# A change to a kernel

A Trainium2 kernel in raw Bass. Each change is traced through the code before it is run; then its result is given, and at the end why.

## The inputs

From the reference program:

~~~python
D_MODEL = 1024
BATCH = 1
SEQ = 512
DEPTH = 1
N_META = 16
HEAD_DIM = 64
SB_HEADS = D_MODEL // (2 * HEAD_DIM)
RW_HEADS = D_MODEL // (2 * HEAD_DIM)
SB_WIDTH = SB_HEADS * HEAD_DIM
RW_WIDTH = RW_HEADS * HEAD_DIM
DECAY_LORA = 64
AAA_LORA = 64
GATE_LORA = 128
RW_SHIFT_WIDTH = 3 * RW_WIDTH + DECAY_LORA + AAA_LORA + GATE_LORA
P_IN = 3 * SB_WIDTH + RW_SHIFT_WIDTH + 2 * D_MODEL
D_FF = -(-8 * D_MODEL // (3 * 256)) * 256
Q_BLOCK = 128
RMS_EPS = 1e-6
GN_EPS = 64e-5
kernel_name = 'hybrid_stickbreak_rwkv7_block'
_drawn_inputs = setup_inputs
def setup_inputs(seed: int = 0) -> dict:
    key = jax.random.key(seed)
    ks = jax.random.split(key, 26)
    nrm = lambda k, shape, s: jax.random.normal(k, shape, jnp.float32) * s
    L = DEPTH
    return {
        'x': nrm(ks[0], (BATCH, SEQ, D_MODEL), 1.0),
        'meta_tokens': nrm(ks[1], (N_META, D_MODEL), 1.0),
        'norm_mix_pre': 1.0 + nrm(ks[2], (L, D_MODEL), 0.05),
        'norm_mix_post': 1.0 + nrm(ks[3], (L, D_MODEL), 0.05),
        'w_in': nrm(ks[4], (L, D_MODEL, P_IN), D_MODEL ** -0.5),
        'rw_shift_mu': jax.random.uniform(ks[5], (L, RW_SHIFT_WIDTH), jnp.float32),
        'rw_decay_up': nrm(ks[6], (L, DECAY_LORA, RW_WIDTH), 0.5 * DECAY_LORA ** -0.5),
        'rw_decay_base': jax.random.uniform(ks[7], (L, RW_WIDTH), jnp.float32, -6.0, -1.0),
        'rw_aaa_up': nrm(ks[8], (L, AAA_LORA, RW_WIDTH), AAA_LORA ** -0.5),
        'rw_aaa_base': nrm(ks[9], (L, RW_WIDTH), 0.1),
        'rw_gate_up': nrm(ks[10], (L, GATE_LORA, RW_WIDTH), GATE_LORA ** -0.5),
        'rw_k_k': 0.85 + nrm(ks[11], (L, RW_WIDTH), 0.1),
        'rw_k_a': 1.0 + nrm(ks[12], (L, RW_WIDTH), 0.1),
        'rw_r_k': nrm(ks[13], (L, RW_HEADS, HEAD_DIM), 0.1),
        'rw_ln_gain': 1.0 + nrm(ks[14], (L, RW_WIDTH), 0.05),
        'rw_ln_bias': nrm(ks[15], (L, RW_WIDTH), 0.02),
        'w_branch_sb': nrm(ks[16], (L, SB_WIDTH, D_MODEL), SB_WIDTH ** -0.5),
        'w_branch_rw': nrm(ks[17], (L, RW_WIDTH, D_MODEL), RW_WIDTH ** -0.5),
        'w_out': nrm(ks[18], (L, D_MODEL, D_MODEL), D_MODEL ** -0.5),
        'norm_ffn_pre': 1.0 + nrm(ks[19], (L, D_MODEL), 0.05),
        'norm_ffn_post': 1.0 + nrm(ks[20], (L, D_MODEL), 0.05),
        'w_ffn_gate': nrm(ks[21], (L, D_MODEL, D_FF), D_MODEL ** -0.5),
        'w_ffn_up': nrm(ks[22], (L, D_MODEL, D_FF), D_MODEL ** -0.5),
        'w_ffn_down': nrm(ks[23], (L, D_FF, D_MODEL), D_FF ** -0.5),
    }
def setup_inputs(seed=0):
    import zlib
    import numpy as np
    out = dict(_drawn_inputs(seed))
    spreads = {}
    factors = {'rw_decay_up': 5.002, 'rw_aaa_base': 2.815, 'rw_ln_bias': 5.548}
    for name, (base, spread) in spreads.items():
        noise = np.random.default_rng([zlib.crc32(name.encode()), seed]).standard_normal(out[name].shape)
        drawn = base * np.exp(spread * noise) if base else spread * noise
        out[name] = __import__('jax').numpy.asarray(drawn.astype(out[name].dtype))
    for name, factor in factors.items():
        out[name] = (out[name] * factor).astype(out[name].dtype)
    return out
~~~

## The kernel

This version passes the check below. Parts that the changes do not touch are left out, as marked.

~~~python
from contextlib import ExitStack
import concourse.bass as bass
from concourse import mybir
F32 = mybir.dt.float32
F32R = mybir.dt.float32r
U8 = mybir.dt.uint8
ALU = mybir.AluOpType
ACT = mybir.ActivationFunctionType
P = 128
D = 1024
SEQ = 512
META = 16
T = META + SEQ
# ... lines 14 to 17 left out
C = 64
# ... lines 19 to 24 left out
QB = SEQ // P
# ... lines 26 to 34 left out
K_ID, K_TRI, K_CTRI, K_TM, K_BLK, K_LT, K_LE, K_IST, K_CEN, K_RST = 0, 128, 256, 384, 512, 640, 704, 768, 832, 896
NK = K_RST + T
NB = LEVELS * C
RAW = 4
SPL = 2
BLOCKS = (4, 0, 1, 2, 3)
# ... lines 41 to 52 left out
U_FFN = U_OUT + KT
# ... lines 54 to 56 left out
assert U_FFN % SPL == 0 and 2 * FT % RAW == 0 and RAW % SPL == 0
# ... lines 58 to 62 left out
POST_ITEMS = {"lb": ([], [], [], ["lb0", "lb1", "lb2", "lb3"]),
# ... lines 64 to 68 left out
              "out": ([], [], ["out0", "out1"], []), "round": ([], ["hi0", "hi1"], [], ["lo0", "lo1"])}
# ... lines 70 to 82 left out
def tail_steps(lists):
    return [f"{s}{t - i}" for t in range(QB + len(lists) - 1) for i, steps in enumerate(lists)
            if 0 <= t - i < QB for s in steps]
# ... lines 86 to 90 left out
TAIL_FFN = ["silu", "act", "hi", "lo"]
# ... lines 92 to 95 left out
def after(steps, n, step):
    return n * len(steps) + steps.index(step) + 1
LAST_C = NC_ - 1
FIRST_LEVELS = META.bit_length() - 1
KINDS = {"i": "inv", "s": "seq", "a": "att", "h": "sum", "m": "meta", "g": "gate", "u": "unit"}
def order(text):
    return [(KINDS[t[0]], int(t[1:t.index(".")]), t[t.index(".") + 1:]) for t in text.split()]
def signals(steps):
# ... lines 104 to 122 stand in the diff
h0.ln0 i0.xt2 i0.w3 h0.w1 g1.hi a1.z2 h1.exp1 i0.xt3 i0.w4 a1.z1 h1.ln1 h0.w0 i0.xt4 i0.w5 h1.exp0 h1.ln0 g2.hi
a1.z0 s0.sa h1.w1 i1.w1 i1.xt0 h2.exp1 h2.ln1 g3.hi h1.w0 i1.w2 i1.xt1 h2.exp0 h2.ln0 s1.kh s1.bh a0.wm i1.xt2
i1.w3 h2.w1 g4.hi s1.z i1.w4 s1.sa i1.xt3 h3.exp1 h3.ln1 a0.o s1.out i1.w5 i1.xt4 h2.w0 h3.exp0 s2.kh s2.bh
a2.z2 h3.ln0 s2.z i2.xt0 s2.sa i2.w1 a2.z1 h3.w1 s2.out i2.w2 i2.xt1 h4.exp1 h3.w0 h4.ln1 i2.w3 s3.bh s3.kh
i2.xt2 a2.z0 m1.exp h4.exp0 s3.z a1.wm h4.ln0 s3.sa m1.ln i2.w4 i2.xt3 s3.out g5.hi a1.o h4.w1 i2.xt4 i2.w5
h5.exp1 s4.bh s4.kh a3.z2 h5.ln1 s4.z h4.w0 s4.sa a3.z1 i3.xt0 i3.w1 s4.out h5.exp0 h5.ln0 i3.xt1 i3.w2 a3.z0
s5.kh s5.bh h5.w1 g6.hi s5.z h6.exp1 i3.xt2 s5.sa i3.w3 h6.ln1 h5.w0 s5.out h6.exp0 i3.w4 i3.xt3 a2.wm h6.ln0
g7.hi s6.kh s6.bh i3.xt4 i3.w5 h6.w1 s6.z s6.sa i4.xt0 i4.w1 h7.exp1 s6.out h6.w0 h7.ln1 i4.w2 i4.xt1 h7.exp0
g8.hi s7.kh s7.bh h7.ln0 s7.z i4.xt2 i4.w3 s7.sa h7.w1 g9.hi s7.out i4.xt3 i4.w4 h7.w0 a3.wm a2.o i4.xt4 i4.w5
s8.z a3.o s8.sa s8.out
# ... lines 133 to 151 stand in the diff
a2.m2 a2.m3 a2.m1 s3.bh s3.kh a2.m0 s4.bh s4.kh i3.ident a3.m3 a3.m2 a3.m1 s5.kh s5.bh a3.m0 s6.bh s6.kh
i4.ident s7.kh s7.bh
""")
MIX_PE, MIX_ACT, MIX_DVE, MIX_POOL = (signals(t) for t in (ORDER_PE, ORDER_ACT, ORDER_DVE, ORDER_POOL))
def upto(steps, kind, n, step):
    return steps.index((kind, n, step)) + 1
def last_of(steps, kind, n, names):
    return max(upto(steps, kind, n, t) for t in names)
def build(nc, x, meta, w_in, w_sb, w_rw, w_out, w_g, w_u, w_d, decay_up, aaa_up, gate_up,
          vecs, g_mix_pre, g_mix_post, g_ffn_pre, g_ffn_post, kf, kb, out):
    with ExitStack() as ctx:
        def sem(name):
            return ctx.enter_context(nc.semaphore(name))
        base = (nc.sbuf_base + 31) // 32 * 32
        end = nc.sbuf_usable_end
        cursor = [base]
        def sb(name, shape, dt=F32):
            size = 1
            for n in shape[1:]:
                size *= n
            size *= 1 if dt == U8 else 4
            t = nc.alloc_sbuf_tensor_at(name, shape, dt, offset=cursor[0])
            cursor[0] += (size + 31) // 32 * 32
            assert cursor[0] <= end, (name, cursor[0], end)
            return t
        raw = [sb(f"w_raw{i}", [P, 1024]) for i in range(RAW)]
# ... lines 178 to 181 left out
        consts_at = cursor[0]
        consts = sb("consts", [P, NK])
        bytes_ = sb("byte_masks", [P, NB], U8)
        vcol = sb("vec_cols", [P, NVEC + 4])
        small = sb("small", [P, 32])
        gup = sb("gate_up_w", [P, 512])
        ident = consts[:, K_ID:K_ID + P]
        blk = consts[:, K_BLK:K_BLK + P]
        st_lt = consts[:, K_LT:K_LT + C]
        st_id = consts[:, K_IST:K_IST + C]
        st_le = consts[:, K_LE:K_LE + C]
        reset = consts[:, K_RST:K_RST + T]
# ... lines 194 to 199 stand in the diff
        h_hi = sb("h_hi", [P, KT, T], F32R)
        h_lo = sb("h_lo", [P, KT, T], F32R)
        ffn_at = cursor[0]
        cursor[0] = ffn_at - 2 * KT * T * 4
        held_hi = [sb(f"wd_hi{i}", [P, 1024], F32R) for i in range(HELD - SPL)]
        held_lo = [sb(f"wd_lo{i}", [P, 1024], F32R) for i in range(HELD - SPL)]
        assert cursor[0] <= ffn_at
        cursor[0] = ffn_at
        qT = sb("qT", [P, PAIRS, SEQ])
        kv_at = cursor[0]
        kT = sb("kT", [P, PAIRS, T])
        vtok_at = cursor[0]
        vtok = sb("v_tok", [P, QB, 512])
        vmeta = sb("v_meta", [P, 2, HD])
        ar = sb("a_r", [P, 2, PAIRS, TP])
        bk_at = cursor[0]
# ... lines 216 to 220 left out
        bonus_at = cursor[0]
        bonus = sb("bonus", [P, PAIRS, SEQ])
        mix_at = cursor[0]
# ... lines 224 to 229 left out
        norm_end = cursor[0]
        cursor[0] = mix_at
# ... lines 232 to 250 left out
        cursor[0] = max(cursor[0], norm_end)
# ... lines 252 to 255 left out
        cursor[0] = ffn_at
# ... lines 257 to 260 left out
        cursor[0] = vtok_at
        ksq_hi = sb("k_sq_hi", [P, T], F32R)
        cursor[0] = prep_end
        cursor[0] = bonus_at
# ... lines 265 to 268 left out
        aab, xx, ww = (batch(n) for n in ("aab", "x_inv", "w_inv"))
        gate_raw = [sb("gate_raw0", [P, SEQ])]
        xt = [batch(f"xt{i}") for i in range(2)]
        arb, aak, ark, bh, kh, v_tm, z_st, sa_st, s_st = (
            st(n) for n in ("arb", "aak", "ark", "bh", "kh", "v_tm", "z_st", "sa_st", "s_st"))
        NS = 1280
# ... lines 275 to 279 left out
        cursor[0] = sp_at
        sp_lo = sb("softplus_lo", [P, NS], F32R)
        spm_lo = sb("meta_softplus_lo", [P, SEQ], F32R)
        sp_hi = sb("softplus_hi", [P, NS], F32R)
        spm_hi = sb("meta_softplus_hi", [P, SEQ], F32R)
        gate_raw.append(sb("gate_raw1", [P, SEQ]))
        cursor[0] = mix_at
# ... lines 287 to 290 left out
        cursor[0] = kv_at
        osb_hi = sb("osb_hi", [P, PAIRS, SEQ], F32R)
        osb_lo = sb("osb_lo", [P, PAIRS, SEQ], F32R)
        cursor[0] = bk_at
        orw_hi = sb("orw_hi", [P, PAIRS, SEQ], F32R)
        orw_lo = sb("orw_lo", [P, PAIRS, SEQ], F32R)
        cursor[0] = mix_at
# ... lines 298 to 320 left out
        psum = ctx.enter_context(nc.psum_tensor("psum", [P, 8, 512], F32))
# ... lines 322 to 327 left out
        def sides(b, c0, m, n=C, n0=0, n1=C):
# ... lines 329 to 369 left out
        tri_ok = sem("tri_ok")
        mix_zero = sem("mix_zero")
        mix_pe, mix_act, mix_dve, mix_pool = (sem(f"mix_{e}") for e in ("pe", "act", "dve", "pool"))
# ... lines 373 to 438 left out
        def lo_unit(dve, u):
            dve.wait_ge(w_hi_done, u + 1)
            hi, lo = split(u)
            nc.vector.tensor_sub(lo[:], raw[u % RAW][:], hi[:].bitcast(F32)).then_inc(w_split, 1)
        def products(u, w0, outs, xh, xl, kts, last=False):
            hi, lo = w_hi[u % SPL], w_lo[u % SPL]
# ... lines 445 to 453 left out
        WIDTH = [SEQ - P * j for j in range(QB)]
        OFF = [sum(WIDTH[:j]) for j in range(QB + 1)]
        PART = (slice(0, OFF[2]), slice(OFF[2], NS))
        SPAN = {0: slice(0, OFF[1]), 1: slice(OFF[1], OFF[2]), 2: slice(OFF[2], NS)}
        IB, SB_ = 0, 2
        CBANK, QBANKS, GBANK = 4, (5, 6), 7
# ... lines 460 to 626 left out
        def _(act):
# ... lines 628 to 646 left out
            def block_hi(i):
                c0, width = norm_cols(BLOCKS[i])
# ... lines 649 to 669 left out
            s_.activation(vcol[:, 0:NVEC], psum[:, 7, 0:NVEC], ACT.Copy).then_inc(vec_ok, 1)
            hi_unit(act, 2)
            n_shift = 0
            for u, (kind, f, p) in enumerate(ORDER):
# ... lines 674 to 726 left out
                if 19 <= u < 23:
# ... lines 728 to 731 left out
                    s_.activation(vmeta[two, o // 2, :], psum[two, 5, 0:HD], ACT.Copy).then_inc(v_out, 1)
            act.wait_ge(mix_zero, N_ZERO)
            for kind, n, s in ORDER_ACT:
                c = h = n
                if kind == "inv":
                    m = 2 * len(BATCHES[n])
                    j = int(s[-1])
                    if s[0] == "w":
                        act.wait_ge(mix_pe, last_of(MIX_PE, "inv", n, (f"W{j}", f"R{j - 1}")))
                        s_.activation(ww[:, :, 0:m, :], sides(IB, 0, m), ACT.Copy).then_inc(mix_act, 1)
                    else:
                        act.wait_ge(mix_pe, last_of(MIX_PE, "inv", n, (f"W{j + 1}", f"R{j}")))
                        s_.activation(xt[n % 2][:, :, 0:m, :], sides(IB, 256, m), ACT.Copy).then_inc(mix_act, 1)
                if kind == "seq":
                    if s in ("bh", "kh"):
                        act.wait_ge(mix_pe, last_of(MIX_PE, "seq", c, ("T0", "T1", "T2")))
                        dst, c0 = {"bh": (bh, 0), "kh": (kh, 128)}[s]
                        s_.activation(by_side(dst[:]), sides(SB_, c0, 2), ACT.Copy).then_inc(mix_act, 1)
                    if s == "z":
                        act.wait_ge(mix_pe, upto(MIX_PE, "seq", c, "Z"))
                        s_.activation(by_side(z_st[:]), sides(SB_, 0, 2), ACT.Copy).then_inc(mix_act, 1)
                    if s == "sa":
                        act.wait_ge(mix_pe, upto(MIX_PE, "seq", c, "SA"))
                        s_.activation(by_side(sa_st[:]), sides(SB_, 0, 2), ACT.Copy).then_inc(mix_act, 1)
                    if s == "out":
                        act.wait_ge(mix_pe, last_of(MIX_PE, "seq", c, ("OUT",) if c == LAST_C else ("OUT", "S")))
# ... lines 758 to 760 left out
                if kind == "meta":
# ... lines 762 to 764 left out
                    if s == "exp":
                        act.wait_ge(mix_dve, upto(MIX_DVE, "meta", n, "min"))
# ... lines 767 to 769 left out
                        s_.activation(spm_[:], spm_[:], ACT.Ln, bias=1.0).then_inc(mix_act, 1)
                if kind == "sum":
                    z_h = zs[h // 2 % 2][:, h % 2, :]
                    if s[:3] == "exp":
                        act.wait_ge(mix_dve, upto(MIX_DVE, "sum", h, f"min{s[3]}"))
                        part = sp_[:, PART[int(s[3])]]
                        s_.activation(part, part, ACT.Exp).then_inc(mix_act, 1)
                    if s[:2] == "ln":
                        act.wait_ge(mix_act, upto(MIX_ACT, "sum", h, f"exp{s[2]}"))
# ... lines 779 to 785 stand in the diff
                        act.wait_ge(mix_dve, last_of(MIX_DVE, "sum", h, ("s0", "s1")))
                        w = z_h[:, PART[0]]
                        s_.activation(w, w, ACT.Exp).then_inc(mix_act, 1)
                if kind == "att":
                    if s[0] == "z":
                        j = int(s[1])
                        act.wait_ge(mix_pe, upto(MIX_PE, "att", n, f"Q{j}"))
                        d = zs[n % 2][:, :, SPAN[j]]
                        s_.activation(d, psum[:, QBANKS[0]:QBANKS[0] + 2, 0:d.shape[2]], ACT.Copy).then_inc(mix_act, 1)
                    if s == "wm":
                        for h in (2 * n, 2 * n + 1):
                            act.wait_ge(mix_dve, upto(MIX_DVE, "sum", h, "s4"))
                        w = zm[n // 2][64 * (n % 2):64 * (n % 2) + 64, :]
                        s_.activation(w, w, ACT.Exp).then_inc(mix_act, 1)
                    if s == "o":
                        act.wait_ge(mix_pe, upto(MIX_PE, "att", n, "O"))
# ... lines 802 to 888 left out
            with act.Fori(0, N_FFN_LOOP) as i:
                for s in range(RAW):
                    u0 = U_FFN + s
                    if s % 2 == 0:
                        t = s // 2
                        act.wait_ge(w_used, i * RAW + (u0 + 1))
# ... lines 895 to 897 left out
                    act.wait_ge(w_used, i * RAW + (u0 + 2))
                    act.wait_ge(w_in_raw[v % RAW], i * 16 + landed(v))
                    s_.activation(w_hi[v % SPL][:], raw[v % RAW][:], ACT.Copy).then_inc(w_hi_done, 1)
            for k in range(3, FT):
                hi_unit(act, U_DOWN + k)
            for t, b in enumerate(DOWN_ORDER):
                for h, part in enumerate("ab"):
                    act.wait_ge(blocks_done, QB - 1 + 2 * t + h + 1)
# ... lines 906 to 912 left out
        def _(dve):
            v_ = nc.vector
            def norm_lo(n, width, c0, b=None):
                b = 4 + n % 4 if b is None else b
                for h in range(2):
                    dve.wait_ge(n_hi, n + h + 1)
                    v_.tensor_sub(h_lo[:, 4 * h:4 * h + 4, c0:c0 + width], quads(b + h, width),
                                  h_hi[:, 4 * h:4 * h + 4, c0:c0 + width].bitcast(F32)).then_inc(n_lo, 1)
            def mean(i):
                b = BLOCKS[i]
                dve.wait_ge(n_sq, i + 1)
                v_.tensor_scalar(small[:, 8 + b:9 + b], small[:, b:b + 1], 1.0 / D, RMS_EPS,
                                 ALU.mult, ALU.add).then_inc(n_dve, 1)
# ... lines 926 to 937 left out
            def block_lo(i):
                c0, width = norm_cols(BLOCKS[i])
# ... lines 940 to 959 left out
            v_.tensor_scalar(vcol[:, NVEC:NVEC + PAIRS], vcol[:, V_KA:V_KA + PAIRS], -1.0, 1.0,
                             ALU.mult, ALU.add).then_inc(vec_ok, 1)
# ... lines 962 to 966 left out
            for u, (kind, f, p) in enumerate(ORDER):
                if kind in ("xwa", "xg", "r", "k", "v"):
# ... lines 969 to 979 left out
                    v_.scalar_tensor_tensor(dst, diff[:], vcol[:, mu:mu + 1], st[:, 1:T + 1],
                                            ALU.mult, ALU.add).then_inc(shifted, 1)
# ... lines 982 to 985 left out
                if q - 1 in range(PAIRS) and step == 0:
                    dve.wait_ge(bonus_pe, q)
                    m = HALF - META
                    v_.tensor_mul(bonus[:, q - 1, 0:m], psum[:, 6, META:HALF], vv[:, q - 1, C:C + m])
                    v_.tensor_mul(bonus[:, q - 1, m:SEQ], psum[:, 7, 0:HALF], vv[:, q - 1, C + m:TP]).then_inc(bonus_dve, 1)
# ... lines 991 to 995 left out
                if q in range(PAIRS) and step == 1:
# ... lines 997 to 1002 left out
                    v_.tensor_tensor_scan(csum[:], reset, sig_w[:], 0.0, ALU.mult, ALU.add).then_inc(prep_dve, 1)
# ... lines 1004 to 1006 left out
                if q in range(PAIRS) and step == 2:
# ... lines 1008 to 1011 left out
                    v_.tensor_scalar(kmod[:], a_gate[:], vcol[:, V_KA + q:V_KA + q + 1],
                                     vcol[:, NVEC + q:NVEC + q + 1], ALU.mult, ALU.add).then_inc(prep_dve, 1)
                    dve.wait_ge(prep_dve, after(PREP_DVE, q, "k_a"))
                    v_.tensor_mul(kmod[:], kmod[:], kp[q % 2][:]).then_inc(prep_dve, 1)
                    dve.wait_ge(prep_dve, after(PREP_DVE, q, "kmod"))
                    v_.scalar_tensor_tensor(rkp[:], rp[q % 2][:], vcol[:, V_RK + q:V_RK + q + 1], kmod[:],
                                            ALU.mult, ALU.mult).then_inc(prep_dve, 1)
                    dve.wait_ge(prep_dve, after(PREP_DVE, q, "rk"))
                    v_.tensor_copy(rk_hi[:], rkp[:]).then_inc(prep_dve, 1)
                if q in range(PAIRS) and step == 3:
                    dve.wait_ge(prep_act, after(PREP_ACT, q, "exc"))
                    v_.tensor_mul(ar[:, 0, q, PAD:TP], kkn[:], p_exc[:]).then_inc(prep_dve, 1)
# ... lines 1024 to 1029 stand in the diff
                return ap.unsqueeze(1).unsqueeze(1).to_broadcast([P, 2, m, ap.shape[1]])
            for kind, n, s in ORDER_DVE:
                c = h = n
                if kind == "inv":
                    m = 2 * len(BATCHES[n])
                    if s in ("x0", "aab"):
                        dve.wait_ge(mix_pe, last_of(MIX_PE, "inv", n, ("A", "L")))
                    if s == "aab":
                        v_.tensor_tensor(aab[:, :, 0:m, :], sides(IB, 0, m), sides_of(st_lt, m), ALU.mult).then_inc(mix_dve, 1)
# ... lines 1039 to 1047 left out
                if kind == "seq":
                    if s in ("aak", "ark", "arb"):
                        dve.wait_ge(mix_pe, last_of(MIX_PE, "seq", c, ("F", "RB") if c else ("F",)))
                    if s == "aak":
                        v_.tensor_tensor(by_side(aak[:]), sides(SB_, 0, 2, P), sides_of(st_lt, 2), ALU.mult).then_inc(mix_dve, 1)
                    if s == "ark":
                        v_.tensor_tensor(by_side(ark[:]), sides(SB_, 0, 2, P, C, P), sides_of(st_le, 2), ALU.mult).then_inc(mix_dve, 1)
                    if s == "arb":
                        v_.tensor_tensor(by_side(arb[:]), sides(SB_, 256, 2), sides_of(st_le, 2), ALU.mult).then_inc(mix_dve, 1)
                    if s == "v":
                        dve.wait_ge(mix_pe, upto(MIX_PE, "seq", c, "T2"))
                        if c != LAST_C:
                            dve.wait_ge(mix_act, last_of(MIX_ACT, "seq", c, ("bh", "kh")))
                        v_.tensor_copy(by_side(v_tm[:]), sides(SB_, 256, 2)).then_inc(mix_dve, 1)
                    if s == "decay":
                        dve.wait_ge(mix_pe, upto(MIX_PE, "seq", c, "SA"))
                        pcb = pc[:, :, c:c + 1].to_broadcast([P, PAIRS, C])
                        v_.tensor_tensor(z_st[:], s_st[:], pcb, ALU.mult).then_inc(mix_dve, 1)
                    if s == "s":
                        if c:
                            dve.wait_ge(mix_act, upto(MIX_ACT, "seq", c, "out"))
                        else:
                            dve.wait_ge(mix_pe, upto(MIX_PE, "seq", c, "S"))
                        dve.wait_ge(mix_dve, upto(MIX_DVE, "seq", c, "decay"))
                        v_.tensor_tensor(by_side(s_st[:]), sides(SB_, 128, 2), by_side(z_st[:]), ALU.add).then_inc(mix_dve, 1)
                if kind == "gate":
                    if s == "raw":
# ... lines 1075 to 1080 left out
                if kind == "meta":
                    if s == "min":
                        dve.wait_ge(mix_act, upto(MIX_ACT, "meta", n, "z"))
                        if n:
                            dve.wait_ge(mix_pe, upto(MIX_PE, "sum", 4 * n - 1, "C4"))
# ... lines 1086 to 1089 left out
                    if s == "hi":
                        dve.wait_ge(mix_dve, upto(MIX_DVE, "meta", n, "max"))
                        v_.tensor_copy(spm_hi[:], spm_[:]).then_inc(mix_dve, 1)
                    if s == "lo":
                        dve.wait_ge(mix_dve, upto(MIX_DVE, "meta", n, "hi"))
                        v_.tensor_sub(spm_lo[:], spm_[:], spm_hi[:].bitcast(F32)).then_inc(mix_dve, 1)
                if kind == "sum":
                    p = h // 2
                    z_h = zs[p % 2][:, h % 2, :]
                    if s == "min1":
                        dve.wait_ge(mix_act, upto(MIX_ACT, "att", p, "z2"))
                        dve.wait_ge(mix_pool, last_of(MIX_POOL, "att", p, ("m2", "m3")))
                        if h:
                            dve.wait_ge(mix_pe, upto(MIX_PE, "sum", h - 1, "C1"))
                        v_.tensor_scalar(sp_[:, PART[1]], z_h[:, PART[1]], BIG_Z, None, ALU.min).then_inc(mix_dve, 1)
                    if s == "min0":
                        dve.wait_ge(mix_act, last_of(MIX_ACT, "att", p, ("z0", "z1")))
                        dve.wait_ge(mix_pool, last_of(MIX_POOL, "att", p, ("m0", "m1")))
                        if h:
                            dve.wait_ge(mix_pe, upto(MIX_PE, "sum", h - 1, "C4"))
                        v_.tensor_scalar(sp_[:, PART[0]], z_h[:, PART[0]], BIG_Z, None, ALU.min).then_inc(mix_dve, 1)
                    if s[:3] == "max":
                        part = PART[int(s[3])]
                        dve.wait_ge(mix_act, upto(MIX_ACT, "sum", h, f"ln{s[3]}"))
                        v_.tensor_tensor(sp_[:, part], sp_[:, part], z_h[:, part], ALU.max).then_inc(mix_dve, 1)
                    if s[:2] == "hi":
                        part = PART[int(s[2])]
                        dve.wait_ge(mix_dve, upto(MIX_DVE, "sum", h, f"max{s[2]}"))
                        v_.tensor_copy(sp_hi[:, part], sp_[:, part]).then_inc(mix_dve, 1)
                    if s[:2] == "lo":
                        part = PART[int(s[2])]
                        dve.wait_ge(mix_dve, upto(MIX_DVE, "sum", h, f"hi{s[2]}"))
                        v_.tensor_sub(sp_lo[:, part], sp_[:, part], sp_hi[:, part].bitcast(F32)).then_inc(mix_dve, 1)
# ... lines 1123 to 1129 stand in the diff
                            d = zm[h // 4][meta_rows(h), :]
                            v_.tensor_tensor(d, d, psum[meta_rows(h), CBANK, :], ALU.subtract).then_inc(mix_dve, 1)
            for kind, i in LATE:
                if kind in ("recip0", "recip1"):
                    q = int(kind[5])
                    dve.wait_ge(post_act, upto(POST_ACT, "post", i, f"root{q}"))
                    y = yrs[2 * i + q][:]
                    v_.reciprocal(y, y).then_inc(post_dve, 1)
# ... lines 1138 to 1148 left out
                if kind == "out":
                    for q in range(2):
                        dve.wait_ge(post_dve, upto(POST_DVE, "post", i, f"add{q}"))
                        dve.wait_ge(post_pe, upto(POST_PE, "post", i, f"gate{q}"))
                        if i:
                            dve.wait_ge(post_pool, upto(POST_POOL, "post", i - 1, f"lo{q}"))
# ... lines 1155 to 1180 left out
            def out_gain(n):
# ... lines 1182 to 1188 left out
                v_.tensor_scalar(small[:, 12 + b:13 + b], small[:, b:b + 1], 1.0 / D, RMS_EPS,
                                 ALU.mult, ALU.add).then_inc(tail_dve, 1)
                v_.tensor_mul(ztok[b][:, 0:512], bank(OUT_BANKS[b]), grows[:, 0, 0:512]).then_inc(tail_dve, 1)
            def out_norm(n):
# ... lines 1193 to 1195 left out
                v_.scalar_tensor_tensor(resid[:, b, :], ztok[b][:], small[:, 24 + b:25 + b], resid[:, b, :],
                                        ALU.mult, ALU.add).then_inc(tail_dve, 1)
# ... lines 1198 to 1209 left out
            dve.wait_ge(resid_in, 16 * QB)
# ... lines 1211 to 1226 left out
            with dve.Fori(0, N_FFN_LOOP) as i:
                per = 2 * len(TAIL_FFN)
                for s in range(RAW):
                    u0 = U_FFN + s
                    v = u0 + 2
                    dve.wait_ge(w_hi_done, i * RAW + (v + 1))
                    v_.tensor_sub(w_lo[v % SPL][:], raw[v % RAW][:], w_hi[v % SPL][:].bitcast(F32)).then_inc(w_split, 1)
                    if s % 2 == 1:
# ... lines 1235 to 1245 left out
                        v_.tensor_tensor(act_lo[:, bass.ds(tile, 1), :], ffn_u[t][:].unsqueeze(1),
                                         act_hi[:, bass.ds(tile, 1), :].bitcast(F32),
                                         ALU.subtract).then_inc(tail_dve, 1)
            for k in range(2, FT):
                lo_unit(dve, U_DOWN + k)
            for t, b in enumerate(DOWN_ORDER):
                for h, part in enumerate("ab"):
                    c = slice(512 * h, 512 * h + 512)
                    dve.wait_ge(tail_act, len(TAIL_1_ACT) + TAIL_2_ACT.index(f"sq_{part}{t}") + 1)
# ... lines 1255 to 1265 left out
        def _(pe):
            t_ = nc.tensor
# ... lines 1268 to 1276 left out
            def unit_part(u, ks, o, c0, c1):
                hi, lo = split(u)
# ... lines 1279 to 1383 left out
            def heads(bnk, c0, n, moved, terms, opened=0, apart=None):
                rest = terms[opened:]
# ... lines 1386 to 1396 left out
            def quarter(bnk, c0, turned, moved, k0, w, m):
                for q in range(2):
                    for p in (q, 2 + q):
                        for hd in range(2):
                            k = rows(p, hd, turned).start + k0
                            o = rows(p, hd, moved).start + C // 2 - k0
                            x0 = c0 + p % 2 * C + k0
# ... lines 1404 to 1418 left out
            def gate_piece(u, j):
                hi, lo = split(u)
# ... lines 1421 to 1429 left out
            for kind, n, s in ORDER_PE:
                c = h = n
                if kind == "gate":
                    j = int(s[1])
                    if j == 0:
                        pe.wait_ge(w_split, U_MIX + n + 1)
                        if n:
                            pe.wait_ge(mix_dve, upto(MIX_DVE, "gate", n - 1, "raw"))
# ... lines 1438 to 1440 left out
                if kind == "unit":
                    pe.wait_ge(w_split, U_MIX + EARLY + 1)
                    pe.wait_ge(mix_dve, upto(MIX_DVE, "inv", len(BATCHES) - 1, f"x{LAST}"))
                    products(U_MIX + EARLY, 0, [(bank(0), (META, T))], h_hi, h_lo, range(KT)).then_inc(w_used, 1)
                if kind == "inv":
                    chunks = BATCHES[n]
                    x_t = xt[n % 2]
                    if s == "A":
                        if n:
                            pe.wait_ge(mix_dve, upto(MIX_DVE, "inv", n - 1, f"x{LAST}"))
# ... lines 1451 to 1455 left out
                    if s[0] in "WR":
                        j = int(s[1]) - (s[0] == "W")
                        pe.wait_ge(mix_dve, last_of(MIX_DVE, "inv", n, ("aab", "x0") if j == 0 else (f"x{j}",)))
# ... lines 1459 to 1465 left out
                    if s[0] == "Y":
                        j = int(s[1])
                        pe.wait_ge(mix_act, last_of(MIX_ACT, "inv", n, (f"w{j}", f"xt{j - 1}")))
# ... lines 1469 to 1476 left out
                if kind == "seq":
                    if s == "F":
# ... lines 1479 to 1482 left out
                        else:
                            if c > 1:
                                pe.wait_ge(mix_act, upto(MIX_ACT, "seq", c - 1, "out"))
                            pe.wait_ge(mix_dve, upto(MIX_DVE, "seq", c - 1, "s"))
# ... lines 1487 to 1489 left out
                    if s in ("T0", "T1", "T2"):
                        pe.wait_ge(mix_dve, last_of(MIX_DVE, "seq", c, ("aak", "ark", "arb") if c else ("aak",)))
                        if c != LAST_C:
                            pe.wait_ge(mix_pool, last_of(MIX_POOL, "seq", c, ("bh", "kh")))
                        t = (bt, kt, vv)[int(s[1])]
                        mm = heads(SB_, 128 * int(s[1]), C, 1,
                                   [(0, lambda k, p: t[k, p, cols(c)], centring if s == "T2" else identity)])
                    if s == "Z1":
                        pe.wait_ge(mix_dve, upto(MIX_DVE, "seq", c, "v"))
                        mm = opening(SB_, 0, C, 0, (0, a_c, whole(s_st)))
                    if s == "Z":
                        fresh = (1, whole(aak), whole(v_tm))
                        if c:
                            pe.wait_ge(mix_pe, upto(MIX_PE, "seq", c, "Z1"))
                            mm = heads(SB_, 0, C, 0, [(0, a_c, whole(s_st)), fresh], opened=1)
                        else:
                            pe.wait_ge(mix_dve, upto(MIX_DVE, "seq", c, "v"))
                            mm = heads(SB_, 0, C, 0, [fresh])
                    if s == "SA":
                        b, e = divmod(c, 2)
                        pe.wait_ge(mix_act, upto(MIX_ACT, "seq", c, "z"))
                        pe.wait_ge(mix_dve, upto(MIX_DVE, "inv", b, f"x{LAST}"))
                        mm = heads(SB_, 0, C, 1, [(0, of_batch(xt[b % 2], e), whole(z_st))])
                    if s == "OUT1":
                        pe.wait_ge(mix_act, upto(MIX_ACT, "seq", c, "sa"))
                        mm = opening(SB_, 0, C, 0, (0, whole(s_st), r_c))
                    if s == "OUT":
                        fresh = [(1, whole(v_tm), whole(ark)), (1, whole(sa_st), whole(arb))]
                        pe.wait_ge(mix_pe, upto(MIX_PE, "seq", c, "OUT1"))
                        mm = heads(SB_, 0, C, 0, [(0, whole(s_st), r_c)] + fresh, opened=1)
                    if s == "S":
# ... lines 1521 to 1524 left out
                if kind == "meta":
# ... lines 1526 to 1528 left out
                    for q in range(2):
                        mm = t_.matmul(psum[64 * q:64 * q + 64, QBANKS[0], :], km[:, 2 * n + q, :], qT[:, 2 * n + q, :],
                                       start=True, stop=True)
                    mm.then_inc(mix_pe, 1)
                if kind == "att" and s[0] == "Q":
# ... lines 1534 to 1538 left out
                            pe.wait_ge(mix_act, upto(MIX_ACT, "att", n - 2, "o"))
                    else:
                        pe.wait_ge(mix_act, upto(MIX_ACT, "att", n, f"z{j + 1}"))
                    for t in ((0,), (1,), (2, 3))[j]:
                        k0, c0 = META + P * t, OFF[t] - OFF[j]
                        for hr in range(2):
                            mm = t_.matmul(psum[:, QBANKS[hr], c0:c0 + WIDTH[t]], kT[head(hr), n, k0:k0 + P],
                                           qT[head(hr), n, SEQ - WIDTH[t]:SEQ], start=(t == j), stop=True,
                                           skip_group_check=True)
# ... lines 1548 to 1579 stand in the diff
                    pe.wait_ge(mix_act, last_of(MIX_ACT, "sum", 2 * n + 1, ("w1", "w0")))
                    pe.wait_ge(mix_act, upto(MIX_ACT, "att", n, "wm"))
                    if n + 1 < PAIRS:
                        pe.wait_ge(mix_act, upto(MIX_ACT, "att", n + 1, "z0"))
                    else:
                        pe.wait_ge(mix_act, upto(MIX_ACT, "att", n - 1, "o"))
                    for hr in range(2):
                        m = meta_rows(2 * n + hr)
                        t_.matmul(psum[head(hr), QBANKS[1], :], vmeta[m, n // 2, :], zm[n // 2][m, :],
                                  start=True, stop=False)
                    for j in range(QB):
                        for hr in range(2):
                            v0 = (2 * n + hr) * HD
                            mm = t_.matmul(psum[head(hr), QBANKS[1], SEQ - WIDTH[j]:SEQ], vtok[:, j, v0:v0 + HD],
                                           zs[n % 2][:, hr, OFF[j]:OFF[j] + WIDTH[j]], start=False, stop=(j == QB - 1))
                    mm.then_inc(mix_pe, 1)
            for kind, i in LATE:
                if kind == "osb":
                    pe.wait_ge(mix_act, len(MIX_ACT))
                    pe.wait_ge(mix_dve, len(MIX_DVE))
                if kind == "var":
                    for q in range(2):
# ... lines 1602 to 1604 left out
                        t_.matmul(bank(6 + q), blk, ysq[q][:], start=True, stop=True).then_inc(post_pe, 1)
                if kind == "gates":
                    for q in range(2):
                        f0 = (2 * i + q) * P
                        t_.matmul(bank(2 + 2 * i + q), gup[:, f0:f0 + P], sg[:, META:T], start=True, stop=True).then_inc(post_pe, 1)
# ... lines 1610 to 1666 left out
            def ffn_part(s, ks, c0, c1):
                hi, lo = split(U_FFN + s)
# ... lines 1669 to 1756 left out
~~~

## The check

Each version is built for the chip and then run in the instruction-level simulator with its race detector on. The run must end, and the outputs must be finite and agree with the reference within bounds. A version can fail by a data race, a semaphore race, a deadlock, NaN or inf, wrong values, a read of memory that it has not written, or a refusal by the build. The simulator fills memory that was never written with NaN and refuses most reads of bytes that still belong to an earlier tile.

## Change 1, to the kernel above

~~~diff
--- before.py
+++ after.py
@@ -104,19 +104,19 @@
     return [t for t in steps if t[0] not in ("gate", "unit") or t[2] == "raw"]
 ORDER_PE = order("""
 m0.Q i0.A i0.L s0.F a0.Q2 g0.G0 s0.T1 i0.W1 i0.R0 s0.T0 s0.T2 a0.Q1 g0.G1 i0.Y1 a0.Q0 i0.W2 i0.R1 s0.Z m1.Q
-i0.Y2 h0.C3 g1.G0 i0.W3 i0.R2 h0.C2 g1.G1 i0.Y3 a1.Q2 h0.C1 i0.W4 i0.R3 a1.Q1 h0.C0 i0.Y4 g2.G0 i0.W5 i0.R4
-h0.C4 g2.G1 h1.C3 i0.Y5 a1.Q0 i1.A s0.SA i1.L h1.C2 g3.G0 i1.W1 i1.R0 s0.S h1.C1 g3.G1 h1.C0 i1.Y1 s1.F s1.RB
-h1.C4 i1.W2 i1.R1 g4.G0 i1.Y2 s1.T0 h2.C3 s1.T1 s1.T2 i1.W3 i1.R2 h2.C2 g4.G1 s1.Z1 i1.Y3 s1.Z h2.C1 i1.W4 i1.R3
-s1.SA a0.O s1.OUT1 i1.Y4 s1.OUT s1.S h2.C0 i1.W5 i1.R4 s2.F s2.RB h2.C4 i1.Y5 a2.Q2 s2.T0 s2.T1 s2.T2 i2.A i2.L
-h3.C3 g5.G0 s2.Z1 s2.Z i2.W1 i2.R0 s2.SA h3.C2 a2.Q1 s2.OUT1 i2.Y1 s2.OUT s2.S h3.C1 i2.W2 i2.R1 h3.C0 s3.F
-i2.Y2 s3.RB h3.C4 i2.W3 i2.R2 s3.T1 s3.T0 s3.T2 a2.Q0 g5.G1 s3.Z1 s3.Z i2.Y3 h4.C3 g6.G0 s3.SA i2.W4 i2.R3
-s3.OUT1 s3.OUT s3.S h4.C2 i2.Y4 a1.O s4.F s4.RB i2.W5 i2.R4 h4.C1 a3.Q2 s4.T1 s4.T0 s4.T2 i2.Y5 h4.C0 i3.A s4.Z1
-s4.Z i3.L h4.C4 s4.SA a3.Q1 i3.W1 i3.R0 s4.OUT1 s4.OUT s4.S h5.C3 i3.Y1 h5.C2 s5.F s5.RB i3.W2 i3.R1 a3.Q0 s5.T1
-s5.T0 s5.T2 i3.Y2 g6.G1 h5.C1 s5.Z1 s5.Z i3.W3 i3.R2 s5.SA h5.C0 g7.G0 i3.Y3 s5.OUT1 s5.OUT s5.S h5.C4 i3.W4
-i3.R3 s6.F s6.RB h6.C3 g7.G1 i3.Y4 s6.T1 h6.C2 s6.T0 s6.T2 i3.W5 i3.R4 g8.G0 s6.Z1 i3.Y5 s6.Z h6.C1 i4.A i4.L
-s6.SA h6.C0 i4.W1 i4.R0 s6.OUT1 s6.OUT s6.S i4.Y1 h6.C4 i4.W2 s7.F s7.RB i4.R1 g8.G1 s7.T0 s7.T1 s7.T2 i4.Y2
-h7.C3 g9.G0 s7.Z1 s7.Z i4.W3 i4.R2 h7.C2 s7.SA g9.G1 h7.C1 i4.Y3 s7.OUT1 s7.OUT s7.S i4.W4 i4.R3 h7.C0 s8.F
-s8.RB i4.Y4 h7.C4 a2.O s8.T2 i4.W5 i4.R4 s8.Z1 s8.Z i4.Y5 a3.O s8.SA u0.U s8.OUT1 s8.OUT
+i0.Y2 g1.G0 i0.W3 i0.R2 h0.C2 g1.G1 i0.Y3 a1.Q2 h0.C1 i0.W4 i0.R3 a1.Q1 h0.C0 i0.Y4 g2.G0 i0.W5 i0.R4 h0.C4
+g2.G1 i0.Y5 a1.Q0 i1.A s0.SA i1.L h1.C2 g3.G0 i1.W1 i1.R0 s0.S h1.C1 g3.G1 h1.C0 i1.Y1 s1.F s1.RB h1.C4 i1.W2
+i1.R1 g4.G0 i1.Y2 s1.T0 s1.T1 s1.T2 i1.W3 i1.R2 h2.C2 g4.G1 s1.Z1 i1.Y3 s1.Z h2.C1 i1.W4 i1.R3 s1.SA a0.O
+s1.OUT1 i1.Y4 s1.OUT s1.S h2.C0 i1.W5 i1.R4 s2.F s2.RB h2.C4 i1.Y5 a2.Q2 s2.T0 s2.T1 s2.T2 i2.A i2.L g5.G0 s2.Z1
+s2.Z i2.W1 i2.R0 s2.SA h3.C2 a2.Q1 s2.OUT1 i2.Y1 s2.OUT s2.S h3.C1 i2.W2 i2.R1 h3.C0 s3.F i2.Y2 s3.RB h3.C4
+i2.W3 i2.R2 s3.T1 s3.T0 s3.T2 a2.Q0 g5.G1 s3.Z1 s3.Z i2.Y3 g6.G0 s3.SA i2.W4 i2.R3 s3.OUT1 s3.OUT s3.S h4.C2
+i2.Y4 a1.O s4.F s4.RB i2.W5 i2.R4 h4.C1 a3.Q2 s4.T1 s4.T0 s4.T2 i2.Y5 h4.C0 i3.A s4.Z1 s4.Z i3.L h4.C4 s4.SA
+a3.Q1 i3.W1 i3.R0 s4.OUT1 s4.OUT s4.S i3.Y1 h5.C2 s5.F s5.RB i3.W2 i3.R1 a3.Q0 s5.T1 s5.T0 s5.T2 i3.Y2 g6.G1
+h5.C1 s5.Z1 s5.Z i3.W3 i3.R2 s5.SA h5.C0 g7.G0 i3.Y3 s5.OUT1 s5.OUT s5.S h5.C4 i3.W4 i3.R3 s6.F s6.RB g7.G1
+i3.Y4 s6.T1 h6.C2 s6.T0 s6.T2 i3.W5 i3.R4 g8.G0 s6.Z1 i3.Y5 s6.Z h6.C1 i4.A i4.L s6.SA h6.C0 i4.W1 i4.R0 s6.OUT1
+s6.OUT s6.S i4.Y1 h6.C4 i4.W2 s7.F s7.RB i4.R1 g8.G1 s7.T0 s7.T1 s7.T2 i4.Y2 g9.G0 s7.Z1 s7.Z i4.W3 i4.R2 h7.C2
+s7.SA g9.G1 h7.C1 i4.Y3 s7.OUT1 s7.OUT s7.S i4.W4 i4.R3 h7.C0 s8.F s8.RB i4.Y4 h7.C4 a2.O s8.T2 i4.W5 i4.R4
+s8.Z1 s8.Z i4.Y5 a3.O s8.SA u0.U s8.OUT1 s8.OUT
 """)
 ORDER_ACT = order("""
 m0.z m0.exp a0.z2 m0.ln h0.exp1 i0.w1 i0.xt0 a0.z1 s0.bh s0.kh h0.ln1 a0.z0 i0.xt1 s0.z i0.w2 g0.hi m1.z h0.exp0
@@ -133,19 +133,18 @@
 """)
 ORDER_DVE = order("""
 m0.min i0.aab s0.aak i0.x0 h0.min1 m0.max m0.hi m0.lo g0.raw i0.x1 s0.v h0.max1 h0.hi1 h0.lo1 h0.min0 i0.x2
-h0.s3 g0.lo h0.s2 h0.max0 h0.hi0 h0.lo0 i0.x3 g1.raw h1.min1 h0.s1 g1.lo h0.s0 i0.x4 h1.max1 h1.hi1 h1.lo1
-h1.min0 h0.s4 h1.s3 i0.x5 g2.raw h1.max0 h1.hi0 i1.x0 i1.aab s0.decay h1.s2 h1.lo0 g2.lo s0.s h1.s1 h2.min1
-g3.raw h1.s0 i1.x1 s1.ark s1.arb h2.min0 h1.s4 s1.aak h2.max1 h2.hi1 h2.lo1 g3.lo i1.x2 h2.s3 h2.max0 s1.v h2.s2
-h2.hi0 h2.lo0 g4.raw i1.x3 g4.lo h2.s1 s1.decay h3.min1 h3.max1 h3.hi1 i1.x4 h3.lo1 s1.s h2.s0 s2.aak s2.arb
-s2.ark h3.min0 i1.x5 h2.s4 s2.v i2.aab i2.x0 h3.s3 h3.max0 h3.hi0 s2.decay h3.s2 h3.lo0 i2.x1 h3.s1 s2.s h4.min1
-h3.s0 i2.x2 s3.arb s3.ark s3.aak h3.s4 m1.min h4.max1 h4.hi1 s3.v h4.lo1 h4.min0 g5.raw i2.x3 h4.s3 s3.decay
-h4.max0 h4.hi0 m1.max s3.s i2.x4 h4.lo0 m1.hi m1.lo h4.s2 g5.lo s4.ark s4.aak s4.arb h5.min1 h4.s1 i2.x5 s4.v
-h4.s0 i3.aab i3.x0 s4.decay h5.max1 h5.hi1 h4.s4 h5.lo1 h5.min0 h5.s3 s4.s i3.x1 h5.s2 s5.aak s5.arb s5.ark
-h5.max0 h5.hi0 i3.x2 h5.lo0 s5.v g6.raw h5.s1 h6.min1 g6.lo s5.decay h5.s0 h6.max1 h6.hi1 h6.lo1 i3.x3 s5.s
-h6.min0 h5.s4 s6.ark s6.aak h6.s3 s6.arb g7.raw i3.x4 h6.s2 h6.max0 g7.lo s6.v h6.hi0 h6.lo0 i3.x5 h6.s1 i4.x0
-i4.aab s6.decay h6.s0 h7.min1 i4.x1 s6.s h7.min0 h6.s4 s7.ark s7.aak s7.arb h7.max1 h7.hi1 h7.lo1 g8.raw i4.x2
-h7.s3 g8.lo s7.v h7.max0 h7.s2 s7.decay h7.hi0 h7.lo0 g9.raw h7.s1 i4.x3 g9.lo s7.s h7.s0 s8.arb s8.ark i4.x4
-s8.aak h7.s4 s8.v i4.x5
+g0.lo h0.s2 h0.max0 h0.hi0 h0.lo0 i0.x3 g1.raw h1.min1 h0.s1 g1.lo h0.s0 i0.x4 h1.max1 h1.hi1 h1.lo1 h1.min0
+h0.s4 i0.x5 g2.raw h1.max0 h1.hi0 i1.x0 i1.aab s0.decay h1.s2 h1.lo0 g2.lo s0.s h1.s1 h2.min1 g3.raw h1.s0 i1.x1
+s1.ark s1.arb h2.min0 h1.s4 s1.aak h2.max1 h2.hi1 h2.lo1 g3.lo i1.x2 h2.max0 s1.v h2.s2 h2.hi0 h2.lo0 g4.raw
+i1.x3 g4.lo h2.s1 s1.decay h3.min1 h3.max1 h3.hi1 i1.x4 h3.lo1 s1.s h2.s0 s2.aak s2.arb s2.ark h3.min0 i1.x5
+h2.s4 s2.v i2.aab i2.x0 h3.max0 h3.hi0 s2.decay h3.s2 h3.lo0 i2.x1 h3.s1 s2.s h4.min1 h3.s0 i2.x2 s3.arb s3.ark
+s3.aak h3.s4 m1.min h4.max1 h4.hi1 s3.v h4.lo1 h4.min0 g5.raw i2.x3 s3.decay h4.max0 h4.hi0 m1.max s3.s i2.x4
+h4.lo0 m1.hi m1.lo h4.s2 g5.lo s4.ark s4.aak s4.arb h5.min1 h4.s1 i2.x5 s4.v h4.s0 i3.aab i3.x0 s4.decay h5.max1
+h5.hi1 h4.s4 h5.lo1 h5.min0 s4.s i3.x1 h5.s2 s5.aak s5.arb s5.ark h5.max0 h5.hi0 i3.x2 h5.lo0 s5.v g6.raw h5.s1
+h6.min1 g6.lo s5.decay h5.s0 h6.max1 h6.hi1 h6.lo1 i3.x3 s5.s h6.min0 h5.s4 s6.ark s6.aak s6.arb g7.raw i3.x4
+h6.s2 h6.max0 g7.lo s6.v h6.hi0 h6.lo0 i3.x5 h6.s1 i4.x0 i4.aab s6.decay h6.s0 h7.min1 i4.x1 s6.s h7.min0 h6.s4
+s7.ark s7.aak s7.arb h7.max1 h7.hi1 h7.lo1 g8.raw i4.x2 g8.lo s7.v h7.max0 h7.s2 s7.decay h7.hi0 h7.lo0 g9.raw
+h7.s1 i4.x3 g9.lo s7.s h7.s0 s8.arb s8.ark i4.x4 s8.aak h7.s4 s8.v i4.x5
 """)
 ORDER_POOL = order("""
 i0.ident s0.kh s0.bh a0.m3 a0.m2 a0.m1 a0.m0 a1.m2 a1.m3 a1.m1 i1.ident a1.m0 s1.kh s1.bh i2.ident s2.kh s2.bh
@@ -194,6 +193,7 @@
         fixed_end = cursor[0]
         cursor[0] = consts_at + 4 * K_TRI
         tri_r = sb("tri_r", [P, 3 * P], F32R)
+        all_r = sb("all_r", [P, P], F32R)
         cursor[0] = consts_at + 4 * K_RST
         km = sb("k_meta", [P, PAIRS, C])
         cursor[0] = fixed_end
@@ -779,7 +779,7 @@
                         part = sp_[:, PART[int(s[2])]]
                         s_.activation(part, part, ACT.Ln, bias=1.0).then_inc(mix_act, 1)
                     if s == "w1":
-                        act.wait_ge(mix_dve, last_of(MIX_DVE, "sum", h, ("s2", "s3")))
+                        act.wait_ge(mix_dve, upto(MIX_DVE, "sum", h, "s2"))
                         w = z_h[:, PART[1]]
                         s_.activation(w, w, ACT.Exp).then_inc(mix_act, 1)
                     if s == "w0":
@@ -1024,6 +1024,9 @@
                     dve.wait_ge(prep_dve, after(PREP_DVE, q, "bneg"))
                     v_.tensor_mul(bt[:, q, PAD:TP], bneg[:], p_inv[:]).then_inc(prep_dve, 1)
             dve.wait_ge(mix_zero, N_ZERO)
+            v_.tensor_add(all_r[:], consts[:, K_TRI:K_TRI + P],
+                          consts[:, K_TRI + P:K_TRI + 2 * P]).then_inc(tri_ok, 1)
+            dve.wait_ge(tri_ok, 1)
             v_.tensor_copy(tri_r[:], consts[:, K_TRI:K_TRI + 3 * P]).then_inc(tri_ok, 1)
             dve.wait_ge(bonus_kept, 16)
             def sides_of(ap, m):
@@ -1123,7 +1126,10 @@
                     if s[0] == "s":
                         j = int(s[1])
                         dve.wait_ge(mix_pe, upto(MIX_PE, "sum", h, f"C{j}"))
-                        if j < QB:
+                        if j == 2:
+                            d = z_h[:, OFF[2]:NS]
+                            v_.tensor_tensor(d, d, psum[:, CBANK, 0:NS - OFF[2]], ALU.subtract).then_inc(mix_dve, 1)
+                        elif j < QB:
                             d = z_h[:, OFF[j]:OFF[j] + WIDTH[j]]
                             v_.tensor_tensor(d, d, psum[:, CBANK, SEQ - WIDTH[j]:SEQ], ALU.subtract).then_inc(mix_dve, 1)
                         else:
@@ -1548,32 +1554,41 @@
                     mm.then_inc(mix_pe, 1)
                 if kind == "sum":
                     j = int(s[1])
-                    if j in (3, 2):
+                    def add(c0, w, part, t, first=False, last=False):
+                        return t_.matmul(psum[:, CBANK, c0:c0 + WIDTH[t]], w, part[:, OFF[t]:OFF[t] + WIDTH[t]],
+                                         start=first, stop=last, skip_group_check=True)
+                    own, rest, every = tri_r[:, 0:P], tri_r[:, P:2 * P], all_r[:]
+                    if j == 2:
                         pe.wait_ge(mix_dve, last_of(MIX_DVE, "sum", h, ("hi1", "lo1")))
-                    else:
-                        pe.wait_ge(mix_dve, last_of(MIX_DVE, "sum", h, ("hi1", "lo1", "hi0", "lo0")))
-                    if j == 3:
                         if h:
                             pe.wait_ge(mix_dve, upto(MIX_DVE, "sum", h - 1, "s4"))
                         else:
-                            pe.wait_ge(tri_ok, 1)
+                            pe.wait_ge(tri_ok, 2)
+                        for part in (sp_hi, sp_lo):
+                            add(0, own, part, 2, first=(part is sp_hi))
+                            add(P, every, part, 3)
+                            mm = add(WIDTH[2], own, part, 3)
                     else:
-                        i = 0 if j == 4 else j + 1
-                        pe.wait_ge(mix_dve, upto(MIX_DVE, "sum", h, f"s{i}"))
+                        pe.wait_ge(mix_dve, last_of(MIX_DVE, "sum", h, ("hi1", "lo1", "hi0", "lo0")))
+                    if j == 1:
+                        pe.wait_ge(mix_dve, upto(MIX_DVE, "sum", h, "s2"))
                         for part in (sp_hi, sp_lo):
-                            t_.matmul(psum[:, CBANK, SEQ - WIDTH[i]:SEQ], tri_r[:, P:2 * P],
-                                      part[:, OFF[i]:OFF[i] + WIDTH[i]], start=False, stop=False,
-                                      skip_group_check=True)
+                            add(P, own, part, 1, first=(part is sp_hi))
+                            add(2 * P, every, part, 2)
+                            mm = add(3 * P, every, part, 3)
+                    if j == 0:
+                        pe.wait_ge(mix_dve, upto(MIX_DVE, "sum", h, "s1"))
+                        for part in (sp_hi, sp_lo):
+                            add(P, rest, part, 1)
+                            mm = add(0, own, part, 0)
                     if j == 4:
+                        pe.wait_ge(mix_dve, upto(MIX_DVE, "sum", h, "s0"))
+                        for part in (sp_hi, sp_lo):
+                            add(0, rest, part, 0)
                         pe.wait_ge(mix_dve, last_of(MIX_DVE, "meta", h // 4, ("hi", "lo")))
                         for part in (spm_hi, spm_lo):
                             mm = t_.matmul(bank(CBANK), tri_r[:, 2 * P:3 * P], part[:], start=False, stop=(part is spm_lo),
                                            skip_group_check=True)
-                    else:
-                        for part in (sp_hi, sp_lo):
-                            mm = t_.matmul(psum[:, CBANK, SEQ - WIDTH[j]:SEQ], tri_r[:, 0:P],
-                                           part[:, OFF[j]:OFF[j] + WIDTH[j]], start=(j == 3 and part is sp_hi),
-                                           stop=False, skip_group_check=True)
                     mm.then_inc(mix_pe, 1)
                 if kind == "att" and s == "O":
                     pe.wait_ge(mix_act, last_of(MIX_ACT, "sum", 2 * n, ("w1", "w0")))
~~~

### Trace

1. The diff, in order.
   - `ORDER_PE`: every `hN.C3` is dropped.
   - `ORDER_DVE`: every `hN.s3` is dropped.
   - SBUF: new `all_r`, [P, P] F32R, placed after `tri_r` in the overlay on `consts`.
   - ACT `w1`: waits on `s2` only.
   - DVE before the mix loop: a `tensor_add` into `all_r`, then a wait on `tri_ok` 1. The `tensor_copy` into `tri_r` is now the second increment.
   - DVE `s2`: subtracts `psum[:, CBANK, 0:384]` from `z_h[:, 896:1280]`.
   - PE `sum` (bank 4): new `add` helper; C2, C1, C0 and C4 rewritten.

2. Constants. `WIDTH` = 512, 384, 256, 128. `OFF` = 0, 512, 896, 1152, 1280. `PART` = 0:896 and 896:1280. Blocks 2 and 3 are part 1; blocks 0 and 1 are part 0.

3. Does C2 put the right sums under the right queries? Old C2 and C3 aligned queries to the bank's right end. In the new layout block 2 (queries 256..511) is at columns 0:256 and block 3 (queries 384..511) at 256:384. `add(P, every, part, 3)` writes columns 128:256, the last 128 queries of block 2, with block 3's full column sum. Old code reached the same total by `tri_r[:, 0:P]` and then `tri_r[:, P:2 * P]` on block 3. `add(WIDTH[2], own, part, 3)` writes 256:384. `s2` reads 0:384 against `z_h[:, 896:1280]`, in the order block 2, block 3. The indices agree.

4. Do the start flags hold? The Trainium skill's PSUM page says a first matmul clears the bits of the whole 2 KiB bank on the quadrants it writes, and a later one overwrites where the bit is clear. In C2 only the `sp_hi` own-2 matmul starts. Then 128:256 accumulates, 256:384 is clear and gets overwritten, and the `sp_lo` pass adds to all three. In C1, own-1 starts at 128:512, every-2 adds at 256:512 and every-3 at 384:512. In C0, rest-1 completes 128:512 to totals; own-0 spans 0:512, overwriting 0:128, whose bits are clear, and adding elsewhere. C4 adds rest-0 and the meta term over 0:512. The sums match the old running total.

5. Is bank 4 safe between steps? C2 of h waits for `s4` of h-1 (or `tri_ok` 2), C1 waits for `s2`, C0 for `s1`, C4 for `s0`. DVE's `s{j}` waits on `C{j}`. Every hand-over in the bank is ordered.

6. Are the softplus buffers overwritten early? `min1` of h waits on C1 of h-1. Part 1 (blocks 2 and 3) is last read in C1, through every-2 and every-3. `min0` waits on C4; block 1 is last read in C0 and block 0 in C4. Both hold. C1, C0 and C4 wait on `hi1 lo1 hi0 lo0`; C2 on `hi1 lo1`.

7. Does `w1` lose a wait? It exponentiates 896:1280. The single `s2` now writes all of that range, so waiting on it is enough.

8. Could the shorter orders lock up? For h0, DVE runs `h0.lo1`, `h0.min0`, `i0.x2`, `g0.lo`, `h0.s2`, while PE runs `i0.Y2 g1.G0 i0.W3 i0.R2 h0.C2`. G0 of g1 needs `g0.raw`, which comes earlier on DVE. C2 needs `hi1`/`lo1`, earlier too. In the middle, `h3.C2` needs `h2.s4`; DVE issues `h2.s4` after `h2.C4`, which PE issues before `h3.C2`. At the end, `h7.C2` follows `h6.C4`, and DVE has `h6.s4` before `h7.max1 h7.hi1 h7.lo1`. No visible wait names `C3` or `s3`; whether lines left out do cannot be told. The order closes on printed lines.

9. Is `tri_ok` sound? DVE increments to 1 after `all_r`, waits for 1, then increments to 2 after `tri_r`. PE waits for 2. The add reads K_TRI and K_CTRI before the in-place copy, with the wait between them. The source columns 128:256 and 256:384 are still the constants at that point. The F32R output on DVE and F32R operands on PE match the existing `tri_r` use.

10. Where does `all_r` lie? `cursor[0] = consts_at + 4 * K_TRI` starts at column 128 of `consts`. `tri_r` takes 3 * 128 * 4 = 1536 bytes, columns 128:512. `all_r` therefore takes 512 bytes at columns 512:640. The table gives `K_BLK` = 512 and `K_LT` = 640. So `all_r` covers exactly `blk = consts[:, K_BLK:K_BLK + P]`. No other mask is touched, and `fixed_end` does not move.

11. Is `blk` dead by then? Earlier reads in preparation are in lines left out; the last visible bonus hand-over, `dve.wait_ge(bonus_pe, q)` with q up to 4, precedes the new write on the DVE. But PE's LATE loop has, under `var`, `t_.matmul(bank(6 + q), blk, ysq[q][:], start=True, stop=True)`. LATE runs after the mix loop and the `osb` step waits for `len(MIX_DVE)`, which follows the `all_r` write. The read is ordered after the overwrite, so it is no race, and the bytes are written, so it is no NaN. No printed line restores columns 512:640.

12. What does that matmul now compute? `all_r` is K_TRI plus K_CTRI. The old running total needed these two to make a full column sum, so it is a 128 by 128 matrix of ones. `blk` serves the per-head variance: partitions hold two heads of 64 (`psum[64 * q:64 * q + 64, ...]`), so it must be block diagonal. With all ones, each head's variance becomes the sum over both heads of a pair, changed also by any scale that `blk` carried. For like heads the variance at least doubles, so y is scaled by about 0.71 or less before gain and bias; with unlike heads the ratio differs per token. `recip` then works on a positive finite number. The RWKV branch is wrong by tens of percent while all stays finite. The enlarged `rw_ln_bias` and `norm_mix_post` do not undo a per-head, per-token error.

13. Weighing. The regrouped prefix sums, flags and waits all close. The fault met is the placement of `all_r` over `blk`, which the group norm reads after the mix; it holds on every schedule and yields finite, wrong numbers. A refusal of the read as another tile's bytes is less likely, since `consts` and `tri_r` already share bytes in this kernel under explicit offsets. The forecast is wrong values.

Verdict before the run: it gives wrong values (chance of passing: 4 in 100).

### Result

The version read memory that it had not written, or went out of bounds.

~~~text
RuntimeError: Attempt to read data for sbuf tensor consts_57 (id: 14) accessed memory that's potentially conflicting with
  - all_r_63 (line 172, 
~~~

## Trying a fix

Steps 10 and 11 found it: the refused read of `consts_57` fits `blk` in LATE, and `all_r_63` owns its columns 512:640. The message is cut after "line 172, ". `all_r` needs 128 dead columns; behind `km`, 1152:1280 lie within the spent `reset`.

~~~diff
--- before.py
+++ after.py
@@ -194,7 +194,7 @@
         cursor[0] = consts_at + 4 * K_TRI
         tri_r = sb("tri_r", [P, 3 * P], F32R)
-        all_r = sb("all_r", [P, P], F32R)
         cursor[0] = consts_at + 4 * K_RST
         km = sb("k_meta", [P, PAIRS, C])
+        all_r = sb("all_r", [P, P], F32R)
         cursor[0] = fixed_end
         h_hi = sb("h_hi", [P, KT, T], F32R)
~~~

`km` takes columns 896:1152 and `all_r` 1152:1280, short of the end of `consts` at 1424, so `blk` survives. The last printed `reset` read is the DVE scan, which later `prep_dve` waits cover before the `tensor_add`. The space total is unchanged. What remains is a left-out read of those columns, or a fault in the regrouped sums that the refusal hid; by the printed lines the flags and waits close, so a pass is likely. Chance of passing: 88 in 100.

The patched version passed the check.

The pass confirms that moving `all_r` off columns 512:640 ends the refusal, with the regrouped sums and shorter orders kept; the patched version was not run on a chip. It cures the fault, adds no wait and gives up no part of the change. `km` at 896:1152 rests on `PAIRS` = 4, which `SB_HEADS` = 8 suggests but no printed line sets. Fresh space at `fixed_end` is another place, if SBUF has room.

## Why change 1 failed

The rule is the check's: most reads of bytes that belong to another tile are refused, and this one was. Before the change, no printed tile lay over `blk` after its load. `tri_r` escapes because the last printed read of its columns through `consts` is the copy that fills it.

A chip would be harmed: by the code, `blk` would hold the sum of the `K_TRI` and `K_CTRI` columns in place of its own values, giving wrong group norms (not run).

The trace in hindsight. Steps 10 to 12 reached the overlap and its late reader. Step 13 then ranked the outcome wrongly: "A refusal of the read as another tile's bytes is less likely, since `consts` and `tri_r` already share bytes". Sharing bytes was taken as permission, but no printed line reads columns 128:512 through `consts` after the `tensor_copy`. Step 11's "the bytes are written, so it is no NaN" looked at whether the bytes were written and not at which tile held them.

Step 12 also errs. The printed `factors` enlarge `rw_decay_up`, `rw_aaa_base` and `rw_ln_bias`, not `norm_mix_post`. Its "about 0.71 or less" allows for a scale below one in `blk` but assumes none above one, which the printed lines do not give; the block-diagonal form of `blk` is likewise inferred. The quoted `psum[64 * q:64 * q + 64, ...]` is the `meta` step's product of `km` and `qT`, so it does not show how the group norm lays out its heads.

To carry over. When a tile is added to a hand-placed overlay, list the named slices of the older tensor in its byte range and look for reads through the older name after the new write, with no write through the older name in between. In this simulator most such reads are refused before any wrong value can be compared.
